# A change to a kernel

A Trainium2 kernel in Tile. Each change is traced through the code before it is run; then its result is given, and at the end why.

## The inputs

From the reference program:

~~~python
D_MODEL = 1024
BATCH = 1
SEQ = 512
DEPTH = 1
D_SC = 512
SC_KERNEL = 3
D_POOL = 512
POOL_WINDOWS = (2, 4, 8, 16)
N_POOL_GROUPS = 4
POOL_GROUP = D_POOL // N_POOL_GROUPS
POOL_OUT_GROUP = D_MODEL // N_POOL_GROUPS
D_CONF = 512
CONF_KERNEL = 31
N_DIFF_HEADS = 4
DIFF_HEAD_DIM = 64
D_DIFF_QK = N_DIFF_HEADS * 2 * DIFF_HEAD_DIM
D_DIFF_V = N_DIFF_HEADS * 2 * DIFF_HEAD_DIM
Q_BLOCK = 128
N_BRANCHES = 4
N_IN = 3 * D_SC + D_POOL + 2 * D_CONF + 2 * D_DIFF_QK + D_DIFF_V + N_BRANCHES * D_MODEL
D_FF = 2816
FFN_KERNEL = 3
EPS = 1e-6
_first_inputs = first_inputs
_narrow_inputs = first_inputs
GDN_HEADS = 8
GDN_HEAD_DIM = 64
GDN_WIDTH = GDN_HEADS * GDN_HEAD_DIM
GDN_CONV = 4
GDN_CHUNK = 64
RWKV_HEADS = 8
RWKV_HEAD_DIM = 64
RWKV_WIDTH = RWKV_HEADS * RWKV_HEAD_DIM
DECAY_LORA = 64
ICLR_LORA = 64
GATE_LORA = 160
RWKV_COLS = 3 * RWKV_WIDTH + DECAY_LORA + ICLR_LORA + GATE_LORA
D_IN = 3 * GDN_WIDTH + GDN_WIDTH + 2 * GDN_HEADS + RWKV_COLS + 2 * D_MODEL
def setup_inputs(seed=0):
    out = dict(first_inputs(seed))
    for name, value in second_inputs(seed + 1).items():
        if name != "x":
            out[name + "_2"] = value
    for name, value in third_inputs(seed + 2).items():
        if name != "x":
            out[name + "_3"] = value
    return out
def setup_inputs(seed=0):
    import zlib
    import numpy as np
    out = dict(_drawn_inputs(seed))
    spreads = {}
    factors = {'gla_norm_w_3': 7.984,
     'a_log_f_3': 15.733,
     'd_skip_3': 64.0,
     'conv_b_3': 3.526,
     'dt_bias_f_3': 6.243,
     'dt_bias_b_3': 5.582,
     'a_log_b_3': 6.359,
     'ssm_norm_w_3': 3.505,
     'norm2_w_3': 4.302}
    for name, (base, spread) in spreads.items():
        noise = np.random.default_rng([zlib.crc32(name.encode()), seed]).standard_normal(out[name].shape)
        drawn = base * np.exp(spread * noise) if base else spread * noise
        out[name] = __import__('jax').numpy.asarray(drawn.astype(out[name].dtype))
    for name, factor in factors.items():
        out[name] = (out[name] * factor).astype(out[name].dtype)
    return out
~~~

## The kernel

This version passes the check below. Parts that the changes do not touch are left out, as marked.

~~~python
import numpy as np
from contextlib import ExitStack, contextmanager
import concourse.bass as bass
import concourse.tile as tile
from concourse import mybir
F32 = mybir.dt.float32
F32R = mybir.dt.float32r
I32 = mybir.dt.int32
BF16 = mybir.dt.bfloat16
AF = mybir.ActivationFunctionType
ALU = mybir.AluOpType
AX = mybir.AxisListType
PSUM = bass.MemoryType.PSUM
DRAM = bass.MemoryType.DRAM
P = 128
S = 512
EPS = 1e-6
PIECE = 8
HP = 4000
# ... lines 20 to 26 left out
class Params:
    def __init__(self):
        self.parts, self.at, self.n = [], {}, 0
    def add(self, name, arr):
# ... lines 31 to 33 left out
        self.at[name] = (self.n, arr.shape[1])
        self.parts.append(arr)
        self.n += arr.shape[1]
def at(rows, p0):
# ... lines 38 to 42 left out
def prep(i, only=(1, 2, 3)):
# ... lines 44 to 51 left out
    p.add("conv_3", i["conv_w_3"][0].reshape(4, 24, P).transpose(2, 1, 0))
    p.add("conv_b_3", vec(i["conv_b_3"][0]))
# ... lines 54 to 80 left out
    p.add("mu_2", np.concatenate([vec(mu[:1792]), at(mu[1792:, None], 0)], 1))
    p.add("a_log_2", at(i["a_log_2"][0][:, None], 64))
    p.add("dt_bias_2", at(i["dt_bias_2"][0][:, None], 64))
# ... lines 84 to 88 left out
    for n in ("dt_bias", "a_log"):
        p.add(n + "_3", at(np.concatenate([i[n + "_f_3"][0], i[n + "_b_3"][0]])[:, None], 64))
# ... lines 91 to 95 left out
    wi = i["w_in_3"][0]
    pk3[:, :16], pk3[:, 32:48], pk3[:, 64:] = wi[:, 3072:3088], wi[:, 3088:3104], wi[:, 8224:8288]
    names = {
        1: ("w_in", "sc_out", "conf_out", "diff_out", "w_o", "ffn_up", "ffn_down"),
        2: ("w_in_2", "w_branch_rwkv_2", "w_branch_gdn_2", "w_out_2", "w_ffn_in_2", "w_ffn_out_2"),
        3: ("w_in_3", "w_pa_3", "w_pb_3", "w_out_3", "w_gate_3", "w_up_3", "w_down_3"),
    }
    W = {n: i[n][0] for b in only for n in names[b]}
# ... lines 104 to 131 left out
    c.add("gla", np.concatenate([m.astype(f) for m in lv] + [2 * (s_ == t_).astype(f)], 1))
    return {
        "x": channels(i["x"][0]),
        "ctx": channels(i["ctx_3"][0]),
        "rs16": np.ascontiguousarray(rs16),
        "gup": np.concatenate([at(i["gla_up_f_3"][0], 0)[:32], at(i["gla_up_b_3"][0], 0)[:32]], 0),
        "w": np.zeros((-(-nb // PIECE), P, PIECE * P), np.float32),
        "wa": np.concatenate([ada_cols(i["w_ada_2"][0]), ada_cols(i["w_ada_3"][0])], 1),
        "lora": lora,
        "par": np.concatenate(p.parts, 1),
        "con": np.concatenate(c.parts, 1),
    }, p, c, W
def stream(w, order, W):
# ... lines 145 to 151 stand in the diff
        nc = self.nc
        self.V, self.A, self.G, self.T = nc.vector, nc.scalar, nc.gpsimd, nc.tensor
        self.base = ctx.enter_context(tc.tile_pool(name="base", bufs=1))
        self.mm = ctx.enter_context(tc.tile_pool(name="mm", bufs=1, space=PSUM))
        self.dr = ctx.enter_context(tc.tile_pool(name="dr", bufs=1, space=DRAM))
        self.uid = 0
        self.phases, self.bg = [], []
        self.order, self.pieces, self.loaded = [], {}, 0
        self.par = self.new([P, p.n], tag="par")
        nc.sync.dma_start(self.par, ap["par"])
        self.con = self.new([P, c.n], tag="con")
        self.V.tensor_scalar(self.par[:, :p.halved], self.par[:, :p.halved], 0.5, None, op0=ALU.mult)
# ... lines 164 to 169 left out
    def new(self, shape, dt=F32, tag="t", bufs=None, pool=None):
        self.uid += 1
        kw = {} if bufs is None else {"bufs": bufs}
        return (pool or self.base).tile(list(shape), dt, tag=tag, name=f"{tag}{self.uid}", **kw)
    @contextmanager
    def phase(self, banks=None, **tags):
        self.uid += 1
        with ExitStack() as ctx:
            sb = ctx.enter_context(self.tc.tile_pool(name=f"sb{self.uid}", bufs=1, reuse_waits="tile"))
            ps = None
            if banks:
                ps = ctx.enter_context(self.tc.tile_pool(name=f"ps{self.uid}", bufs=1, space=PSUM, reuse_waits="tile"))
            self.phases.append((sb, ps, tags, banks or {}))
            yield
            self.phases.pop()
    def tile(self, tag, n=S, dt=F32):
        for sb, _, tags, _ in reversed(self.phases):
            if tag in tags:
                bufs, width = tags[tag] if isinstance(tags[tag], tuple) else (tags[tag], S)
                return self.new([P, width], dt, tag=tag, bufs=bufs, pool=sb)[:, :n]
        raise KeyError(tag)
    def bank(self, tag, n=S):
        if tag == "mm":
            return self.new([P, n], F32, tag=tag, bufs=3, pool=self.mm)
        for _, ps, _, banks in reversed(self.phases):
# ... lines 195 to 197 left out
    def ring(self, dt=F32R):
        return self.new([P, S], dt, tag="h", bufs=16)
    def first(self, n=HP):
        return self.tc.high_priority(offset=n)
    def run(self, *gens):
        gens = list(gens)
        while gens:
            for g in list(gens):
                if next(g, self) is self:
                    gens.remove(g)
    busy = 0
    def tick(self):
        if not self.busy:
            return
        for g in list(self.bg):
            if next(g, self) is self:
                self.bg.remove(g)
    def q(self, name, j=None, n=1):
        a, m = self.p.at[name]
        return self.par[:, a:a + m] if j is None else self.par[:, a + j:a + j + n]
    def k(self, name):
        a, m = self.c.at[name]
        return self.con[:, a:a + m]
    def ada(self, which, c, ctx=False, chain=None):
        n = c.shape[2]
        s, th = [self.new([P, 8, n], tag="adas", bufs=2) for _ in range(2)]
        half = chain.t(8 * n).rearrange("p (k n) -> p k n", n=n)
        self.V.tensor_scalar(half, c, 0.5, None, op0=ALU.mult)
        self.A.activation(th, half, AF.Tanh)
        self.V.scalar_tensor_tensor(s, th, 1.0, half, op0=ALU.add, op1=ALU.mult)
# ... lines 228 to 230 left out
        for o in range(6):
            acc = [self.tile("ac", 1024) for _ in range(2 if ctx and o < 2 else 1)]
            for k in range(8):
                raw = self.tile("wa", 1024)
                at = ((which * 6 + o) * 8 + k) * 1024
                self.nc.sync.dma_start(raw, self.ap["wa"][:, at:at + 1024])
                for m, a in enumerate(acc):
# ... lines 238 to 243 left out
            for m, a in enumerate(acc):
# ... lines 245 to 251 left out
    def load(self, n):
        n = min(n, self.ap["w"].shape[0])
        while self.loaded < n:
            i = self.loaded
            with self.first():
# ... lines 257 to 264 left out
    def take(self, blocks):
        out = []
        for b in blocks:
            i, j = divmod(len(self.order), PIECE)
            self.load(i + 1)
            self.order.append(b)
            out.append([a[:, j * P:(j + 1) * P] for a in self.pieces[i]])
# ... lines 272 to 277 left out
    def product(self, ps, w, x, n=slice(0, S)):
        last = len(w) - 1
        for k, (wh, wl) in enumerate(w):
# ... lines 281 to 283 left out
    def lin(self, x, name, col, row=0, xc=None, n=S):
        self.tick()
        out = self.bank("mm")[:, :n]
        outc = self.bank("mm")[:, :256] if xc else None
        if xc is None:
            for k in range(len(x[0])):
                w = self.take([(name, row + P * k, col)])
                self.ahead()
                (wh, wl), last = w[0], len(x[0]) - 1
                self.T.matmul(out, lhsT=wh, rhs=x[0][k], start=k == 0, stop=False)
                self.T.matmul(out, lhsT=wh, rhs=x[1][k], start=False, stop=False)
                self.T.matmul(out, lhsT=wl, rhs=x[0][k], start=False, stop=k == last)
            return out
        w = self.take([(name, row + P * k, col) for k in range(len(x[0]))])
        self.product(outc, w, xc, slice(0, 256))
        self.product(out, w, x)
        self.ahead()
        return out, outc
    def lins(self, x, *what):
        ps = [self.bank("mm") for _ in what]
        w = [self.take([(name, P * k, col) for k in range(len(x[0]))]) for name, col in what]
        for n in HALVES:
            for p, ws in zip(ps, w):
                self.product(p, ws, x, n)
            yield n, ps
        self.ahead()
    def tokens(self, x, outs, name, col, xc=None, outs_c=()):
        self.tick()
        blocks = []
        at = len(self.order)
        self.take([(name, P * k, col + P * e) for k in range(8) for e in range(2)])
        for i in range(8):
            a, j = divmod(at + 2 * i, PIECE)
            blocks.append([half[:, j * P:(j + 2) * P] for half in self.pieces[a]])
        for y, os in ((x, outs), (xc, outs_c)):
            for tt, o in enumerate(os):
# ... lines 320 to 326 left out
                with self.first():
                    self.A.activation(o, ps, AF.Copy)
        self.ahead()
    def rms(self, c, X, g, shift=None, n=S, ring=None):
        r = Rms(c)
        for k, x in enumerate(X):
            r.add(x, k, slice(0, n))
        h = self.rings(ring)
        r.into(h, X, g, shift, slice(0, n))
        return h
    def rings(self, ring=None):
        h = [], []
        for _ in range(8):
            for x in h:
                x.append(ring() if ring else self.ring())
        return h
    def split(self, dst, src, alloc):
        hi, lo = alloc(), alloc()
        self.A.activation(hi, src, AF.Copy)
        self.V.tensor_tensor(lo, src, hi.bitcast(F32), op=ALU.subtract)
        dst[0].append(hi)
        dst[1].append(lo)
# ... lines 349 to 352 left out
    def ffn(self, h, up, down, mid, out):
        m = {}
        def ups(a, b):
            for j in range(a, b):
                if j % 11 == 0:
                    m[j // 11] = [], []
                if j:
                    g, u = [self.lin(h, *w) for w in up(j)]
                else:
                    (_, (g, u)), _ = self.lins(h, *up(j))
                self.split(m[j // 11], mid(j, g, u), lambda: self.tile("p", dt=F32R))
# ... lines 364 to 366 left out
        for o in range(8):
            out(o, self.lin(m[0], down, P * o), slice(0, S))
            self.tick()
        ups(11 + FFN_HEAD, 22)
        for o in range(7):
            out(o, self.lin(m[1], down, P * o, 11 * P), slice(0, S), True)
# ... lines 373 to 375 left out
        ps = self.bank("mm")
# ... lines 377 to 381 left out
class Rms:
    def __init__(self, c, scale=None):
        self.c, self.acc, self.seen, self.scale = c, c.t(), set(), scale
    def add(self, x, k, n):
        z = self.c.z
        kw = {} if self.scale is None else {"scale": self.scale[:, k:k + 1]}
# ... lines 388 to 396 left out
        ps = self.c.bank(m)
# ... lines 398 to 401 left out
    def rsqrt(self, v):
        z, V = self.c.z, self.c.z.V
        y, a = [z.new([P, v.shape[1]], tag="nw", bufs=12) for _ in range(2)]
        V.tensor_scalar(y.bitcast(I32), v.bitcast(I32), 1, None, op0=ALU.logical_shift_right)
        V.tensor_scalar(y.bitcast(I32), y.bitcast(I32), -1, 0x5f3759df, op0=ALU.mult, op1=ALU.add)
        for _ in range(3):
# ... lines 408 to 416 left out
        ps = self.c.bank(w * P)
        z.T.matmul(ps, lhsT=z.ones, rhs=d, start=True, stop=True)
        return ps
    def rstd(self, n, inner=None):
# ... lines 421 to 423 left out
        if inner is None:
# ... lines 425 to 430 left out
    def into(self, h, X, g, shift, n, r=None):
        z = self.c.z
        r = self.spread(self.rstd(n) if r is None else r)
        for k in range(8):
# ... lines 435 to 437 left out
            if shift is None:
                z.A.activation(hi, t, AF.Copy)
                z.V.tensor_tensor(lo, t, hi.bitcast(F32), op=ALU.subtract)
            else:
                z.A.activation(hi, t, AF.Identity, bias=shift[:, k:k + 1])
                z.V.scalar_tensor_tensor(lo, t, shift[:, k:k + 1], hi.bitcast(F32), op0=ALU.add, op1=ALU.subtract)
class Chain:
    def __init__(self, z, sb, ps):
        self.z, self.sb, self.ps = z, sb, ps
# ... lines 447 to 449 left out
        return self.z.new([P, n], tag="sm" + self.sb, bufs=8)
    def bank(self, n=S):
        return self.z.bank(self.ps)[:, :n]
    def rstd(self, ss, n, eps=None):
        r = self.t(ss.shape[1])
        self.z.A.activation(r, ss, AF.Ln, scale=1.0 / n, bias=self.z.eps if eps is None else eps)
        self.z.A.activation(r, r, AF.Exp, scale=-0.5)
        return r
    def sumsq(self, tiles, mat=None, n=S):
        ps = self.bank(n)
        for k, x in enumerate(tiles):
            sq = self.t(n)
            self.z.A.activation(sq, x, AF.Square)
            self.z.T.matmul(ps, lhsT=mat if mat is not None else self.z.ones, rhs=sq, start=k == 0,
                            stop=k == len(tiles) - 1)
        return ps
    def softplus(self, x, bias, rows, n=S):
        V, A = self.z.V, self.z.A
        add, mult = ALU.add, ALU.mult
        a, b = rows
        y, e, d, s = [self.t(n)[a:b] for _ in range(4)]
        V.tensor_scalar(y, x, bias, None, op0=add)
        A.activation(e, y, AF.Abs)
        A.activation(e, e, AF.Exp, scale=-1.0)
        V.tensor_scalar(d, e, 2.0, None, op0=add)
        V.reciprocal(d, d)
        V.tensor_tensor(e, e, d, op=mult)
        V.tensor_tensor(s, e, e, op=mult)
# ... lines 478 to 480 left out
        V.scalar_tensor_tensor(d, d, 1.0, e, op0=add, op1=mult)
        V.tensor_scalar(y, y, 0.0, None, op0=ALU.max)
        V.scalar_tensor_tensor(y, d, 2.0, y, op0=mult, op1=add)
        return y
    def transposes(self, src, dst=None, n=4, scale=1.0):
        ps = self.bank()
        for c in range(n):
            self.z.T.transpose(ps[:, c * P:(c + 1) * P], src[:, c * P:(c + 1) * P], self.z.ident)
        if dst is None:
            dst = self.t(n * P)
        ps = ps[:, :n * P]
        self.z.A.activation(dst, ps if len(dst.shape) == 2 else ps.rearrange("p (c n) -> p c n", c=n) if len(dst.shape) == 3 else
                             ps.rearrange("p (c e n) -> p c e n", c=n, e=2), AF.Copy, scale=scale)
        return dst
    def pair(self):
        t = self.z.tile("c" + self.sb, 1024).rearrange("p (c n) -> p c n", c=4)
        two = lambda i: t[:, i].rearrange("p (x n) -> p x n", n=64)[:, 0:4:3]
        u = t.rearrange("p c (x n) -> p c x n", n=64)[:, :, 0:4:3]
        return t, u, t[:, :, 64:192], two
# ... lines 500 to 507 left out
    def invert(self, Lt, out):
        z, V, A, T = self.z, self.z.V, self.z.A, self.z.T
        quad = lambda x: x.rearrange("p (u n) -> p u n", u=4)
        Tt, Ti = self.t(), self.t()
        out.append(Tt)
        bc = lambda x, n: x.unsqueeze(1).to_broadcast([P, 4, n])
        V.tensor_tensor(quad(Tt), quad(Lt), bc(z.k("m1"), P), op=ALU.mult)
        V.tensor_tensor(quad(Tt), bc(z.ident, P), quad(Tt), op=ALU.subtract)
        self.transposes(Tt, Ti)
        yield
        odd = lambda x, b: x.rearrange("p (g two b) -> p g two b", two=2, b=b)[:, :, 1, :]
        for b in (2, 4, 8, 16, 32):
            half = Ti.rearrange("p (g two b) -> p g two b", two=2, b=b)[:, :, 0, :]
# ... lines 521 to 525 left out
            for u in range(4):
                T.matmul(ps[:n, 64 * u:64 * u + 64].rearrange("p (g b) -> p g b", b=b), lhsT=low[:, u * n:u * n + n],
                         rhs=half[:, u * per:(u + 1) * per], start=True, stop=True)
# ... lines 529 to 548 left out
        ps = self.bank(256)
# ... lines 550 to 555 left out
        ps = self.bank(256)
# ... lines 557 to 561 left out
def load_x(z, src, tag):
    X = [z.tile(tag) for _ in range(8)]
# ... lines 564 to 570 left out
def begin(z, src, which):
    with z.phase({"aux": 4}, x=8, f=8, wa=(2, 1024), ac=(3, 1024)):
        X = load_x(z, src, "x")
# ... lines 574 to 590 left out
def modulation(z, which):
    V = z.V
    mod = z.new([P, 64], tag=f"mod{which}")
# ... lines 594 to 601 left out
    z.mod = mod
def tail(z, m, src, dst, which, after):
    V, mult, add = z.V, ALU.mult, ALU.add
    s = f"_{which}" if which > 1 else ""
    with z.phase({"aux": 2}, x=8, p=34, f=9, wa=(2, 1024), ac=(2, 1024)):
        c = Chain(z, "f", "aux")
        X = load_x(z, src, "x")
# ... lines 609 to 620 left out
        for n, ps in z.lins(m, (w, 768), (w, 896)):
# ... lines 622 to 631 left out
        def out(o, ps, n, last=False):
# ... lines 633 to 645 left out
            with z.first(2 * HP):
                if own:
                    by = r1.rstd(n)
# ... lines 649 to 655 left out
            if own:
                by = r1.spread(by)
# ... lines 658 to 667 left out
def silu_conv(z, c, ps, w, n):
    a, th = c.t(), c.t()
    z.A.activation(a, ps, AF.Copy, scale=w[:, n - 1:n])
    conv(z, a, ps, w, n)
    z.A.activation(th, a, AF.Tanh)
    z.V.scalar_tensor_tensor(a, th, 1.0, a, op0=ALU.add, op1=ALU.mult)
    return a
def gated(z, h, x, gate, y):
    th = z.tile("f")
    g = z.lin(h, *gate)
    with z.first():
        z.A.activation(th, g, AF.Tanh, scale=0.5)
    return th, z.lin(x, *y)
def aside(z, ps, dst, o, silu=False):
    t = z.tile("t")
    with z.first():
        z.A.activation(t, ps, AF.Tanh, scale=0.5)
        if silu:
            z.V.scalar_tensor_tensor(t, t, 1.0, ps, op0=ALU.add, op1=ALU.mult)
    z.nc.sync.dma_start(dst[:, o * S:o * S + S], t)
def first(z, h):
    V, A, T = z.V, z.A, z.T
    mult, add, sub = ALU.mult, ALU.add, ALU.subtract
    with z.phase({"aux": 1, "sc": 2, "tp": 1, "o": 1}, qk=12, d=4, p=24, cv=8, f=6, a=6):
# ... lines 692 to 695 left out
        ps = f.bank(2)
        T.matmul(ps, lhsT=z.ones[:64], rhs=pr[:64], start=True, stop=True)
# ... lines 698 to 708 left out
        (_, two), _ = z.lins(h, *(("w_in", 3072 + P * j) for j in range(2)))
# ... lines 710 to 716 left out
        for half in range(2):
            z.tokens(h, [v[:, half * 256:half * 256 + 256] for v in vt], "w_in", 4096 + 256 * half)
        diff = []
        for hd in range(4):
            ops = z.bank("o")
            for i in range(4):
# ... lines 723 to 745 left out
                at = ac.t()
# ... lines 747 to 756 left out
        for j in range(4):
            a = z.lin(h, "w_in", 2048 + P * j)
            g = z.lin(h, "w_in", 2560 + P * j)
            th, o = z.tile("cv"), z.tile("cv")
# ... lines 761 to 781 left out
        def branch(x, at, w):
            pooled = w == "pool_w"
            for o in range(8):
# ... lines 785 to 787 left out
                th, y = gated(z, h, part, ("w_in", at + P * o), y)
# ... lines 789 to 818 left out
        ps = f.bank()
# ... lines 820 to 822 left out
        A.activation(mu, ps, AF.Copy, scale=1.0 / 512)
# ... lines 824 to 826 left out
        for j in range(4):
# ... lines 828 to 830 left out
            th = f.t()
            A.activation(th, s, AF.Tanh)
            V.scalar_tensor_tensor(s, th, 1.0, s, op0=add, op1=mult)
            z.split(conf, s, p)
        branch(conf, 6656, "conf_out")
        dd = [], []
        for o in diff:
            z.split(dd, o, p)
        branch(dd, 7680, "diff_out")
        m = [], []
        for o in range(8):
            z.split(m, acc[o], z.ring)
# ... lines 843 to 848 left out
        z.A.activation(b, u, AF.Copy, scale=w[:, 2:3])
        conv(z, b, u, w, 3)
        z.V.tensor_tensor(a, a, b, op=ALU.mult)
        return a
    return mid
def second(z, h):
    V, A, T = z.V, z.A, z.T
    mult, add, sub = ALU.mult, ALU.add, ALU.subtract
    ch = lambda x: x.rearrange("p (c n) -> p c n", c=4)
    gt = z.new([P, 16 * S], tag="gt", pool=z.dr)
    yo = z.new([P, 8 * S], tag="yo", pool=z.dr)
    if True:
        with z.phase({"r": 3, "g": 2}, fr=6, fg=8, q=4, ra=12, ga=10, vz=(1, 1024), cra=(2, 1024), cga=(2, 1024), lw=(2, 384), mra=(6, 256), mga=(6, 256), t=1):
            omu = z.new([P, 15], tag="omu")
            V.tensor_scalar(omu, z.q("mu_2"), -1.0, 1.0, op0=mult, op1=add)
            def mix(ps, j, tag, rows=slice(0, P)):
                o = z.tile(tag)
                with z.first():
# ... lines 867 to 870 left out
            (_, two), _ = z.lins(h, ("w_in_2", 3600), ("w_in_2", 3728))
            wa = mix(two[0], 12, "q")
            A.activation(wa[:64], wa[:64], AF.Tanh)
            g1 = mix(two[1], 13, "q")
            pk = z.lin(h, "pk_2", 0)
            g2 = mix(pk, 14, "q", slice(0, 32))
            for g, n in ((g1, P), (g2, 32)):
                A.activation(g[:n], g[:n], AF.Tanh, scale=0.5)
                V.tensor_scalar(g[:n], g[:n], 0.5, 0.5, op0=mult, op1=add)
            c = Chain(z, "ga", "g")
            rows = c.t()
            V.memset(rows, 0.0)
            A.activation(rows[32:40], pk[32:40], AF.Tanh, scale=0.5)
# ... lines 884 to 895 left out
            gd = z.new([8, S], tag="gd", pool=z.dr)
            z.nc.gpsimd.dma_start(gd, rows[:8])
            tok = ch(c.transposes(rows, z.tile("q")))
            def lins(j):
                rkv = [mix(z.lin(h, "w_in_2", 2064 + 512 * m + P * j), j + 4 * m, "fr") for m in range(3)]
                qkv = []
                for m in range(3):
                    ps = z.lin(h, "w_in_2", 512 * m + P * j)
                    with z.first():
                        qkv.append(silu_conv(z, Chain(z, "fg", "g"), ps, z.q("conv_gdn_2", 4 * (j + 4 * m), 4), 4))
                ps = z.lin(h, "w_in_2", 1536 + P * j)
                zz = z.tile("fg")
                with z.first():
                    A.activation(zz, ps, AF.Tanh, scale=0.5)
                    V.scalar_tensor_tensor(zz, zz, 1.0, ps, op0=add, op1=mult)
                return rkv, qkv, zz
            vz = z.tile("vz", 1024).rearrange("p (c n) -> p c n", c=4)
            V.memset(vz[:, :, 64:192], 0.0)
            gates = iter(range(16))
            now = lins(0)
            for j in range(4):
                rkv, qkv, zz = now
                z.run(rwkv(z, j, rkv, wa, g1, g2, vz, yo), gdn(z, j, qkv, zz, gd, tok, yo))
                if j < 3:
                    now = lins(j + 1)
                for _, o in zip(range((2, 2, 2, 10)[j]), gates):
                    aside(z, z.lin(h, "w_in_2", (4912 + P * o if o < 8 else 3888 + P * (o - 8))), gt, o)
        with z.phase(None, f=8, acc=8, ys=16):
            acc = []
            yr, yg = ([], []), ([], [])
            for k in range(8):
                t = z.tile("f")
                z.nc.sync.dma_start(t, yo[:, k * S:k * S + S])
                z.split(yr if k < 4 else yg, t, lambda: z.tile("ys", dt=F32R))
            def gate(o):
                th = z.tile("f")
                z.nc.sync.dma_start(th, gt[:, o * S:o * S + S])
                return th
            for o in range(8):
                th = gate(o)
                t = z.tile("acc")
                V.scalar_tensor_tensor(t, th, 1.0, z.lin(yr, "w_branch_rwkv_2", P * o), op0=add, op1=mult)
                acc.append(t)
            m = [], []
            for o in range(8):
                th = gate(8 + o)
                V.scalar_tensor_tensor(th, th, 1.0, z.lin(yg, "w_branch_gdn_2", P * o), op0=add, op1=mult)
                V.tensor_tensor(acc[o], acc[o], th, op=add)
            for o in range(8):
                z.split(m, acc[o], z.ring)
# ... lines 946 to 949 left out
        z.V.tensor_tensor(a, a, u, op=ALU.mult)
# ... lines 951 to 955 left out
def rwkv(z, j, rkv, wa, g1, g2, vz, out):
    V, A, T = z.V, z.A, z.T
    mult, add, sub = ALU.mult, ALU.add, ALU.subtract
# ... lines 959 to 963 left out
    ps = c.bank()
    T.matmul(ps, lhsT=lw[:64, :P], rhs=wa[:64], start=True, stop=True)
    ld = c.t()
    A.activation(ld, ps, AF.Tanh, scale=0.5, bias=z.q("w0_2", j))
    V.tensor_scalar(ld, ld, 1.0, -0.5 * float(np.exp(-0.5)), op0=add, op1=mult)
    ps = c.bank()
    T.matmul(ps, lhsT=lw[64:, :P], rhs=wa[64:], start=True, stop=True)
    a = c.t()
    A.activation(a, ps, AF.Tanh, scale=0.5, bias=z.q("a0_2", j))
    yield
    ps = c.bank()
    T.matmul(ps, lhsT=lw[:, P:2 * P], rhs=g1, start=True, stop=False)
    T.matmul(ps, lhsT=lw[:32, 2 * P:], rhs=g2[:32], start=False, stop=True)
# ... lines 977 to 979 left out
    A.activation(kk, k, AF.Copy, scale=z.q("k_k_2", j))
    rn = c.rstd(c.sumsq([kk], z.bd64), 1)
    V.tensor_tensor(kk, kk, rn, op=mult)
# ... lines 983 to 985 left out
    V.scalar_tensor_tensor(k, u, 1.0, k, op0=add, op1=mult)
    V.tensor_scalar(a, a, 0.5, 0.5, op0=mult, op1=add)
    V.tensor_tensor(a, a, kk, op=mult)
    V.scalar_tensor_tensor(u, r, z.q("r_k_2", j), k, op0=mult, op1=mult)
    ps = c.bank()
    T.matmul(ps, lhsT=z.bd64, rhs=u, start=True, stop=True)
    bonus = c.t()
    V.tensor_tensor(bonus, ps, v, op=mult)
# ... lines 994 to 996 left out
    em, mid, scal = [c.small(4) for _ in range(3)]
    V.tensor_copy(mid, ch(cm)[:, :, 63])
    A.activation(em, mid, AF.Exp)
    V.tensor_tensor(ch(cm), ch(cm), mid.unsqueeze(2).to_broadcast([P, 4, P]), op=sub)
    V.tensor_tensor(ld, cm, ld, op=sub)
    A.activation(ld, ld, AF.Exp)
    V.tensor_tensor(kk, kk, ld, op=mult)
    yield
    A.activation(e, cm, AF.Exp, scale=-1.0)
    V.tensor_tensor(a, a, e, op=mult)
    V.tensor_tensor(k, k, e, op=mult)
    A.activation(cm, cm, AF.Exp)
    V.tensor_tensor(r, r, cm, op=mult)
    V.tensor_tensor(scal[:, :3], ch(cm)[:, :3, 127], em[:, 1:], op=mult)
    yield
    at, bt, kt, rt = kk, a, k, r
# ... lines 1013 to 1015 left out
        ps = c.bank()
# ... lines 1017 to 1021 left out
        V.tensor_tensor(ch(o), ch(ps), mask, op=mult)
        return o
    Tt, Lt = [], []
    for e in range(2):
        Lt.append(scores(e, bt, at, stm))
        yield
    inv = [c.invert(x, Tt) for x in Lt]
    for g_ in inv:
        next(g_)
# ... lines 1031 to 1033 left out
    ak = [ch(scores(e, kt, at, stm)) for e in range(2)]
    yield
    ps = c.bank()
# ... lines 1037 to 1040 left out
    R, gv, atok, _ = c.pair()
    A.activation(gv, ps.rearrange("p (c e n) -> p c e n", c=4, e=2), AF.Copy, scale=-1.0)
    yield
    c.transposes(at, atok, scale=-1.0)
    btok, ktok = [ch(c.transposes(x)) for x in (bt, kt)]
    while inv:
        for g_ in list(inv):
            if next(g_, z) is z:
# ... lines 1049 to 1051 left out
    UW, _, W, U = c.pair()
    for _, ps, x in c.solve(Tt, R, UW):
# ... lines 1054 to 1060 left out
        ps = c.bank()
# ... lines 1062 to 1069 left out
    ps = c.bank()
# ... lines 1071 to 1076 left out
    ps = c.bank()
# ... lines 1078 to 1080 left out
    two = lambda x: x.unsqueeze(1).to_broadcast([P, 2, P])
    V.tensor_tensor(ch(Kb)[:, 1:3], ch(ps)[:, 1:3], two(z.bd64), op=mult)
    V.tensor_tensor(ch(Kb)[:, 1:3], ch(Kb)[:, 1:3], two(z.ident), op=add)
# ... lines 1084 to 1086 left out
        ps = c.bank(P)
        T.matmul(ps, lhsT=Kb[:, n], rhs=Sv[:, n.start - P:n.start], start=True, stop=True)
        V.scalar_tensor_tensor(Sv[:, n], ps, scal[:, i:i + 1], Sv[:, n], op0=mult, op1=add)
        yield
    ps = c.bank()
# ... lines 1092 to 1096 left out
    ps = c.bank()
    T.matmul(ps, lhsT=z.bd64, rhs=Y, start=True, stop=True)
# ... lines 1099 to 1103 left out
    V.tensor_tensor(Y, Y, g, op=mult)
    z.nc.sync.dma_start(out[:, j * S:j * S + S], Y)
    yield
def gdn(z, j, qkv, zz, gd, tok, out):
    V, A, T = z.V, z.A, z.T
    mult, add, sub = ALU.mult, ALU.add, ALU.subtract
    ch = lambda x: x.rearrange("p (c n) -> p c n", c=4)
    c = Chain(z, "ga", "g")
# ... lines 1112 to 1114 left out
        V.scalar_tensor_tensor(x, x, s, rn, op0=mult, op1=mult)
# ... lines 1116 to 1118 left out
    by = lambda a, hd: tok[:, :, a + hd:a + hd + 1].to_broadcast([P, 4, 64])
    Tt, at, inv = [], [], []
    for e in range(2):
        hd = 2 * j + e
        rows = slice(64 * e, 64 * e + 64)
        gb = c.t()
        z.nc.gpsimd.dma_start(gb, gd[hd].partition_broadcast(P))
        A.activation(egb[rows], gb[rows], AF.Exp)
        V.tensor_tensor(ch(gb), ch(gb), tok[:, :, hd:hd + 1].to_broadcast([P, 4, P]), op=sub)
        V.tensor_scalar(gb, gb, 0.0, None, op0=ALU.min)
        A.activation(gb, gb, AF.Exp)
        V.tensor_tensor(ch(gb), ch(gb), inc, op=mult)
        yield
        ps = c.bank()
# ... lines 1133 to 1136 left out
        for i in range(4):
            n = slice(P * i, P * i + P)
            V.scalar_tensor_tensor(l[:, n], ps[:, n], tok[:, i, 32 + hd:33 + hd], gb[:, n], op0=mult, op1=mult)
        ps = c.bank()
# ... lines 1141 to 1143 left out
        V.tensor_tensor(gb, ps, gb, op=mult)
        at.append(ch(gb))
        inv.append(c.invert(l, Tt))
        next(inv[-1])
        yield
    ktok = ch(c.transposes(k))
    R, vtok, ke, _ = c.pair()
    c.transposes(v, vtok)
    V.tensor_tensor(q, q, egb, op=mult)
    for e in range(2):
        o = slice(64 * e, 64 * e + 64)
        V.tensor_tensor(ke[:, :, o], ktok[:, :, o], by(64, 2 * j + e), op=mult)
        V.tensor_tensor(ktok[:, :, o], ktok[:, :, o], by(96, 2 * j + e), op=mult)
    yield
    while inv:
        for g_ in list(inv):
            if next(g_, z) is z:
# ... lines 1161 to 1163 left out
    UW, _, W, U = c.pair()
    for a, ps, x in c.solve(Tt, R, UW):
# ... lines 1166 to 1171 left out
    for e in range(2):
        ps = c.bank()
        o, x = slice(64 * e, 64 * e + 64), slice(64 - 64 * e, P - 64 * e)
        for i in range(4):
            T.matmul(ps[:, i * P:i * P + P], lhsT=UW[:, i, P * e:P * e + P], rhs=at[e][:, i], start=True, stop=True)
# ... lines 1177 to 1179 left out
    ps = c.bank()
# ... lines 1181 to 1184 left out
    ps = c.bank()
# ... lines 1186 to 1192 left out
        ps = c.bank(P)
        T.matmul(ps, lhsT=Kb[:, n], rhs=Sv[:, b], start=True, stop=True)
# ... lines 1195 to 1197 left out
    ps = c.bank()
    for i in range(1, 4):
        n = slice(i * P, i * P + P)
        T.matmul(ps[:, n], lhsT=Sv[:, n.start - P:n.start], rhs=q[:, n], start=True, stop=True)
    V.tensor_tensor(Y[:, P:], Y[:, P:], ps[:, P:], op=add)
    yield
    rn = c.rstd(c.sumsq([Y], z.bd64), 64)
    V.scalar_tensor_tensor(Y, Y, z.q("onorm_2"), rn, op0=mult, op1=mult)
    V.tensor_tensor(Y, Y, zz, op=mult)
    z.nc.sync.dma_start(out[:, (4 + j) * S:(5 + j) * S], Y)
    yield
def third(z, h):
    V, A, T = z.V, z.A, z.T
    mult, add, sub = ALU.mult, ALU.add, ALU.subtract
    half = lambda tag: (lambda: z.tile(tag, 256, F32R))
# ... lines 1213 to 1233 stand in the diff
                for k in range(4):
                    x = c.t()
                    z.nc.sync.dma_start(x, z.ap["ctx"][:, k * S:k * S + S])
# ... lines 1237 to 1243 stand in the diff
                    kp, kpc = z.lin(h, "w_in_3", 512 + P * j, xc=hc)
                    k, kc, q = z.tile("kq"), z.tile("u", 256), z.tile("kq")
                    with z.first():
                        A.activation(k, kp, AF.Copy)
                        A.activation(kc, kpc, AF.Copy)
                    qp = z.lin(h, "w_in_3", P * j)
                    with z.first():
                        A.activation(q, qp, AF.Copy, scale=128 ** -0.5)
                    vt = [z.tile("v") for _ in range(3)]
                    v = [vt[i // 2][:, i % 2 * 256:i % 2 * 256 + 256] for i in range(6)]
                    z.tokens(h, v[:4], "w_in_3", 1024 + 256 * j, hc, v[4:])
                    rg = []
                    for e in range(2):
                        ps = z.lin(h, "w_in_3", 2048 + 256 * j + P * e)
                        t = z.tile("rg")
                        with z.first():
                            A.activation(t, ps, AF.Tanh, scale=0.5)
                            V.scalar_tensor_tensor(t, t, 1.0, ps, op0=add, op1=mult)
                        rg.append(t)
                    return k, kc, q, v[:4], v[4:], rg
                rows = []
                now = lins(0)
                z.run(ssd_rows(z, c, lr, lrc, rows))
                for j in range(4):
                    z.run(gla(z, c, j, *now, lr, lrc, gup, yd))
                    if j < 3:
                        now = lins(j + 1)
# ... lines 1271 to 1282 stand in the diff
                        t = z.tile("t")
                        z.nc.sync.dma_start(t, yd[:, k * S:k * S + S])
                        z.split(y2, t, z.ring)
                    for o in range(8):
                        th = z.tile("t")
                        z.nc.sync.dma_start(th, ga[:, o * S:o * S + S])
                        V.scalar_tensor_tensor(th, th, 1.0, z.lin(y2, "w_pa_3", P * o), op0=add, op1=mult)
                        z.nc.sync.dma_start(acca[:, o * S:o * S + S], th)
                ssd_end(z, h, j, last, zz, ob)
    with z.phase(None, x=6, ys=32, f=6):
        y = [], []
        for k in range(16):
            t = z.tile("x")
            z.nc.sync.dma_start(t, ob[:, k * S:k * S + S])
            z.split(y, t, lambda: z.tile("ys", dt=F32R))
        for o in range(8):
            g, a = z.tile("f"), z.tile("f")
            z.nc.sync.dma_start(g, gb[:, o * S:o * S + S])
            z.nc.sync.dma_start(a, acca[:, o * S:o * S + S])
            V.scalar_tensor_tensor(g, g, 1.0, z.lin(y, "w_pb_3", P * o), op0=add, op1=mult)
            V.tensor_tensor(a, a, g, op=add)
            z.split(m, a, z.ring)
    return m
def third_mid(z, c):
    def mid(j, g, u):
        a = c.t()
        z.A.activation(a, g, AF.Tanh, scale=0.5)
        z.V.scalar_tensor_tensor(a, a, 1.0, g, op0=ALU.add, op1=ALU.mult)
        z.V.tensor_tensor(a, a, u, op=ALU.mult)
        return a
    return mid
def gla(z, c, j, k, kc, q, v, vc, rg, lr, lrc, gup, out):
    V, A, T = z.V, z.A, z.T
    mult, add, sub = ALU.mult, ALU.add, ALU.subtract
    ch = lambda x: x.rearrange("p (c n) -> p c n", n=P)
    ISC = 1.0 / 16
    def gate(d, x, n):
        ps = c.bank(n)
        T.matmul(ps, lhsT=gup[32 * d:32 * d + 16, P * j:P * j + P], rhs=x[32 * d:32 * d + 16], start=True, stop=True)
        y, e = c.t(n), c.t(n)
        A.activation(y, ps, AF.Identity, bias=z.q(("gla_bias_f_3", "gla_bias_b_3")[d], j))
        A.activation(e, y, AF.Abs)
        A.activation(e, e, AF.Exp, scale=-1.0)
        A.activation(e, e, AF.Ln, bias=1.0)
        V.scalar_tensor_tensor(y, y, 0.0, e, op0=ALU.min, op1=sub)
        return y
    b, states = [], []
    for d in range(2):
# ... lines 1331 to 1336 left out
        V.tensor_tensor(dec, end.to_broadcast([P, 256]), s, op=sub)
        A.activation(dec, dec, AF.Exp, scale=ISC)
        V.tensor_tensor(dec, dec, kc, op=mult)
        kt = c.transposes(dec, n=2)
        ps = c.bank(256)
        for i in range(2):
            T.matmul(ps, lhsT=kt[:, i * P:i * P + P], rhs=vc[i], start=i == 0, stop=i == 1)
        st = z.tile("gs", 256)
# ... lines 1345 to 1349 left out
        b.append(s)
        e = c.t()
        last = ch(s)[:, :, 0 if d else P - 1]
        V.tensor_tensor(ch(e), last.unsqueeze(2).to_broadcast([P, 4, P]), ch(s), op=sub)
        A.activation(e, e, AF.Exp, scale=ISC)
        V.tensor_tensor(e, e, k, op=mult)
        kt = ch(c.transposes(e))
        eb = c.small(4)
        A.activation(eb, last, AF.Exp, scale=ISC)
        ss = {}
        for n, i in enumerate((3, 2, 1, 0) if d else range(4)):
            ss[i] = st
            if n < 3:
                ps = c.bank(256)
                T.matmul(ps, lhsT=kt[:, i], rhs=v[i], start=True, stop=True)
                new = z.tile("gs", 256)
                V.scalar_tensor_tensor(new, st, eb[:, i:i + 1], ps, op0=mult, op1=add)
                st = new
        states.append(ss)
# ... lines 1369 to 1371 left out
        b.append(e)
# ... lines 1373 to 1375 left out
    small = z.bank("two", 2 * S)
# ... lines 1377 to 1380 left out
    at = c.t()
    for lev, w in enumerate((64, 32, 16, 8, 4, 2, 1, 0)):
        if w:
            cut = lambda x, s: x.rearrange("p (g two b) -> p g two b", two=2, b=w)[:, :, s, :]
# ... lines 1385 to 1396 left out
        if w >= 32:
# ... lines 1398 to 1403 left out
            if w == 32:
                A.activation(at, big, AF.Copy)
                at = ch(at)
        else:
            for a in range(0, S, 32):
                i, p0 = divmod(a, P)
                col = i % 2 * 192 + (lev - 2) * 32
                T.matmul(small[i // 2][p0:p0 + 32, col:col + 32], lhsT=ek[:, a:a + 32], rhs=eq[:, a:a + 32],
                         start=True, stop=True)
        yield
    for i in range(2):
# ... lines 1415 to 1420 left out
        for p0 in range(0, P, 32):
            rows = slice(p0, p0 + 32)
            V.tensor_tensor(at[rows, 2 * i:2 * i + 2, rows], m[rows, :, :32], m[rows, :, 64:96], op=add)
    yield
    os = z.bank("two", 2 * S)
    os = [os[:, :S], os[:, S:]]
    for m in range(2):
        o = os[m]
        cs = slice(m * P, m * P + P)
        for i in range(4):
            n = slice(i * P, i * P + P)
            T.matmul(o[:, n], lhsT=v[i][:, cs], rhs=at[:, i], start=True, stop=False)
# ... lines 1433 to 1435 left out
    for m in range(2):
        t = c.t()
        V.scalar_tensor_tensor(t, os[m], z.q("gla_norm_3", m), r, op0=mult, op1=mult)
        V.tensor_tensor(t, t, rg[m], op=mult)
        z.nc.sync.dma_start(out[:, (2 * j + m) * S:(2 * j + m + 1) * S], t)
    yield
def ssd_rows(z, ck, pk, pkc, out):
    V, A, T = z.V, z.A, z.T
    mult, add, sub = ALU.mult, ALU.add, ALU.subtract
    R = slice(64, P)
# ... lines 1446 to 1449 left out
    def sums(x, n, m):
        c = ck.t(n)
        off, tot = [z.new([P, 32], tag="off", bufs=4)[:, :n // 16] for _ in range(2)]
# ... lines 1453 to 1500 left out
    wt = bytoken(w, 4, "wt3")
    cum, ecum = z.new([64, S], tag="cum", pool=z.dr), z.new([64, S], tag="ecum", pool=z.dr)
    z.nc.gpsimd.dma_start(cum, c[R])
    e = ck.t()
    A.activation(e[R], c[R], AF.Exp)
    z.nc.gpsimd.dma_start(ecum, e[R])
    le = ck.small(4)
    for rows, x in ends(e, P):
        V.tensor_copy(le[rows], x)
    led = z.new([64, 4], tag="led", pool=z.dr)
    z.nc.gpsimd.dma_start(led, le[R])
    leb = z.new([P, 64, 4], tag="leb")
# ... lines 1513 to 1545 stand in the diff
    X = [xs[:, j * S:j * S + S] for j in range(4)]
    acc = None
    for j in range(4):
        t = z.tile("t")
        if g < ZG:
            z.nc.sync.dma_start(t, gate[:, (4 * g + j) * S:(4 * g + j + 1) * S])
        else:
            ps = z.lin(h, "w_in_3", 3104 + 512 * g + P * j)
            with z.first():
                A.activation(t, ps, AF.Tanh, scale=0.5)
                V.scalar_tensor_tensor(t, t, 1.0, ps, op0=ALU.add, op1=ALU.mult)
        V.tensor_tensor(X[j], X[j], t, op=ALU.mult)
        sq = c.t()
        A.activation(sq, X[j], AF.Square)
        if acc is not None:
# ... lines 1561 to 1565 left out
    for j in range(4):
        V.scalar_tensor_tensor(X[j], X[j], z.q("ssm_norm_3", 4 * g + j), r, op0=ALU.mult, op1=ALU.mult)
        z.nc.sync.dma_start(dst[:, (4 * g + j) * S:(4 * g + j + 1) * S], X[j])
def ssd(z, g, cols, rows):
# ... lines 1570 to 1572 left out
    B, C, xs, Bc, xc = cols
# ... lines 1574 to 1577 left out
    X = [xs[:, j * S:j * S + S] for j in range(4)]
    def bytoken(tiles, n):
        out = []
        for i in range(n):
# ... lines 1582 to 1586 left out
            out.append(o)
        return out
    Bt, xt = ch(G.transposes(B)), bytoken(X, 4)
    Bct, xct = c.transposes(Bc, n=2), bytoken(xc, 2)
# ... lines 1591 to 1611 left out
    for i in range(4):
        n = slice(i * P, i * P + P)
        T.matmul(ps[:, n], lhsT=B[:, n], rhs=C[:, n], start=True, stop=True)
    cb = []
    for n in ("incl", "inclT"):
        t = G.t()
        V.tensor_tensor(ch(t), ch(ps), z.k(n).unsqueeze(1).to_broadcast([P, 4, P]), op=mult)
        cb.append(t)
    for j in range(4):
        A.activation(X[j], X[j], AF.Copy, scale=z.q("d_skip_3", 4 * g + j))
    for j in range(4):
        M, ts = {}, []
        for d in range(2):
            for e in range(2):
# ... lines 1626 to 1628 left out
                for i in range(4):
                    n = slice(i * P, i * P + P)
                    A.activation(m[:, n], m[:, n], AF.Relu, scale=-1.0, bias=tok[:, i, 64 + r:65 + r])
# ... lines 1632 to 1637 left out
            for i in range(4):
                n = slice(i * P, i * P + P)
                T.matmul(ps[:, n], lhsT=states[d][i][:, j * P:j * P + P], rhs=C[:, n], start=True, stop=True)
# ... lines 1641 to 1645 left out
            ts.append(t)
# ... lines 1647 to 1656 left out
def whole(z, out, blocks=(1, 2, 3)):
    src = z.ap["x"]
    z.mod = None
    h = begin(z, src, blocks[0])
    for n, w in enumerate(blocks):
        m = (first, second, third)[w - 1](z, h)
        last = n == len(blocks) - 1
        dst = out if last else z.new([P, 8 * S], tag=f"x{w}", pool=z.dr)
        h = tail(z, m, src, dst, w, None if last else w + 1)
        src = dst
def kernel(**inputs):
# ... lines 1668 to 1675 left out
    with tile.TileContext(nc) as tc:
        with ExitStack() as ctx:
            z = K(ctx, tc, ap, p, c)
# ... lines 1679 to 1683 left out
~~~

## The check

Each version is built for the chip and then run in the instruction-level simulator with its race detector on. The run must end, and the outputs must be finite and agree with the reference within bounds. A version can fail by a data race, a semaphore race, a deadlock, NaN or inf, wrong values, a read of memory that it has not written, or a refusal by the build. The simulator fills memory that was never written with NaN and refuses most reads of bytes that still belong to an earlier tile. Tile gives a tile its slot at its first write; tiles of one tag take their slots in the order in which the code first writes them, while other ready work may be reordered; a deadlock over slots is found when the kernel is built.

## Change 1, to the kernel above

~~~diff
--- before.py
+++ after.py
@@ -145,7 +145,7 @@
     for n, (name, row, col) in enumerate(order):
         w[n // PIECE, :, n % PIECE * P:(n % PIECE + 1) * P] = W[name][row:row + P, col:col + P]
 FFN_HEAD = 2
-FILL, ZG = (4, 4, 4, 99), 4
+FILL, CG, ZG = (4, 4, 4, 99), 2, 0
 class K:
     def __init__(self, ctx, tc, ap, p, c):
         self.tc, self.nc, self.ap, self.p, self.c = tc, tc.nc, ap, p, c
@@ -1213,21 +1213,30 @@
     acca, ga, gb = [z.new([P, 8 * S], tag=n, pool=z.dr) for n in ("acca", "ga", "gb")]
     ob = z.new([P, 16 * S], tag="ob", pool=z.dr)
     yd = z.new([P, 8 * S], tag="yd", pool=z.dr)
-    zz = z.new([P, 4 * ZG * S], tag="zz", pool=z.dr)
-    todo = iter([(8288 + P * o, ga, o) for o in range(8)] + [(9312 + P * o, gb, o) for o in range(8)] +
-                [(3104 + P * o, zz, o, True) for o in range(4 * ZG)])
+    zz, cd, xd = [z.new([P, max(n, 1) * S], tag=a, pool=z.dr) for a, n in (("zz", 4 * ZG), ("cd", 6 * CG), ("xd", 5 * CG))]
+    hc = []
+    def later():
+        for dst, col in ((ga, 8288), (gb, 9312)):
+            for o in range(8):
+                yield lambda: aside(z, z.lin(h, "w_in_3", col + P * o), dst, o)
+        for g in range(CG):
+            for o in range(6):
+                yield lambda: ssd_col(z, h, hc, g, o, cd, xd)
+        for o in range(4 * ZG):
+            yield lambda: aside(z, z.lin(h, "w_in_3", 3104 + P * o), zz, o, True)
+    todo = later()
     def fill(n):
-        for _, (col, *to) in zip(range(n), todo):
-            aside(z, z.lin(h, "w_in_3", col), *to)
+        for _, f in zip(range(n), todo):
+            f()
     m = [], []
     with z.phase(hc=(16, 256), u=(8, 256)):
         if True:
-            with z.phase({"two": 1, "a": 3}, o=4, kq=4, v=6, rg=4, a=15, gs=(9, 256), t=2):
+            with z.phase({"two": 1, "a": 3}, o=4, kq=4, v=6, rg=4, a=15, gs=(9, 256), t=4):
                 c = Chain(z, "a", "a")
-                (col, *to), (col2, *to2) = next(todo), next(todo)
-                (_, two), _ = z.lins(h, ("w_in_3", col), ("w_in_3", col2))
-                aside(z, two[0], *to)
-                aside(z, two[1], *to2)
+                (_, two), _ = z.lins(h, ("w_in_3", 8288), ("w_in_3", 8288 + P))
+                for o in range(2):
+                    next(todo)
+                    aside(z, two[o], ga, o)
                 gup = z.tile("o")
                 z.nc.sync.dma_start(gup[:64], z.ap["gup"])
                 ctx = []
@@ -1237,7 +1246,7 @@
                     ctx += [x[:, :256], x[:, 256:]]
                 lr, lrc = z.tile("o"), z.tile("o")[:, :256]
                 A.activation(lr, z.lin(h, "pk_3", 0), AF.Copy)
-                hc = z.rms(c, ctx, z.mod[:, 56:64], z.mod[:, 48:56], 256, half("hc"))
+                hc += z.rms(c, ctx, z.mod[:, 56:64], z.mod[:, 48:56], 256, half("hc"))
                 fill(2)
                 A.activation(lrc, z.lin(hc, "pkc_3", 0, n=256), AF.Copy)
                 def lins(j):
@@ -1271,12 +1280,12 @@
                     fill(FILL[j])
         with z.phase({"s": 5}, xs=(2, 4 * S), c=5, g=9, st=8, e=8, s=6, t=3):
             last = None
-            new = ssd_cols(z, h, hc, 0)
+            new = ssd_cols(z, h, hc, 0, cd, xd)
             for j in range(4):
                 ssd(z, j, new, rows)
                 last = new[2]
                 if j < 3:
-                    new = ssd_cols(z, h, hc, j + 1)
+                    new = ssd_cols(z, h, hc, j + 1, cd, xd)
                 else:
                     y2 = [], []
                     for k in range(8):
@@ -1513,33 +1522,46 @@
     z.nc.gpsimd.dma_start(leb, led.partition_broadcast(P))
     out += [tok.rearrange("p (c n) -> p c n", n=P), wt, wc, cum, ecum, leb]
     yield
-def ssd_cols(z, h, hc, g):
+def conv4(z, ps, o, th, j, row):
     V, A = z.V, z.A
-    def conv4(ps, o, th, j, row):
-        w = z.q("conv_3", 4 * j, 4)
-        with z.first():
-            A.activation(o, ps, AF.Identity, scale=w[:, 2:3], bias=z.q("conv_b_3", j))
-            oo, xx = [a.rearrange("p (r n) -> p r n", n=row) for a in (o, ps)]
-            for tap, by in ((0, -2), (1, -1), (3, 1)):
-                to = slice(max(0, -by), row - max(0, by))
-                of = slice(max(0, by), row - max(0, -by))
-                V.scalar_tensor_tensor(oo[:, :, to], xx[:, :, of], w[:, tap:tap + 1], oo[:, :, to],
-                                       op0=ALU.mult, op1=ALU.add)
-            A.activation(th, o, AF.Tanh)
-            V.scalar_tensor_tensor(o, th, 1.0, o, op0=ALU.add, op1=ALU.mult)
-        return o
-    one = lambda ps, j, o=None: conv4(ps, z.tile("c") if o is None else o, z.tile("c"), j, 64)
-    two = lambda ps, j: conv4(ps, z.tile("u", 256), z.tile("u", 256), j, 256)
-    ps, psc = z.lin(h, "w_in_3", 7200 + P * g, xc=hc)
-    B, Bc = one(ps, 16 + g), two(psc, 16 + g)
-    C = one(z.lin(h, "w_in_3", 7712 + P * g), 20 + g)
-    xs = z.tile("xs", 4 * S)
-    xc = []
-    for j in range(4):
-        ps, psc = z.lin(h, "w_in_3", 5152 + 512 * g + P * j, xc=hc)
-        one(ps, 4 * g + j, xs[:, j * S:j * S + S])
-        xc.append(two(psc, 4 * g + j))
-    return B, C, xs, Bc, xc
+    w = z.q("conv_3", 4 * j, 4)
+    with z.first():
+        A.activation(o, ps, AF.Identity, scale=w[:, 2:3], bias=z.q("conv_b_3", j))
+        oo, xx = [a.rearrange("p (r n) -> p r n", n=row) for a in (o, ps)]
+        for tap, by in ((0, -2), (1, -1), (3, 1)):
+            to = slice(max(0, -by), row - max(0, by))
+            of = slice(max(0, by), row - max(0, -by))
+            V.scalar_tensor_tensor(oo[:, :, to], xx[:, :, of], w[:, tap:tap + 1], oo[:, :, to],
+                                   op0=ALU.mult, op1=ALU.add)
+        A.activation(th, o, AF.Tanh)
+        V.scalar_tensor_tensor(o, th, 1.0, o, op0=ALU.add, op1=ALU.mult)
+    return o
+def ssd_at(g, o):
+    return ((7200 + P * g, 16 + g), (7712 + P * g, 20 + g))[o] if o < 2 else (5152 + 512 * g + P * (o - 2), 4 * g + o - 2)
+def ssd_col(z, h, hc, g, o, cd, xd):
+    col, j = ssd_at(g, o)
+    ps = z.lin(h, "w_in_3", col, xc=None if o == 1 else hc)
+    for ps, dst, row, n, at in ((ps if o == 1 else ps[0], cd, 64, S, 6 * g + o), (ps[1], xd, 256, 256, 5 * g + max(o - 1, 0))):
+        if n < S and o == 1:
+            continue
+        t, th = [z.tile("t", n) for _ in range(2)]
+        z.nc.sync.dma_start(dst[:, at * n:at * n + n], conv4(z, ps, t, th, j, row))
+def ssd_cols(z, h, hc, g, cd, xd):
+    xs, b, c = z.tile("xs", 4 * S), z.tile("c"), z.tile("c")
+    outs = [b, c] + [xs[:, j * S:j * S + S] for j in range(4)]
+    ctx = [z.tile("u", 256) for _ in range(5)]
+    if g < CG:
+        for o, t in enumerate(outs):
+            z.nc.sync.dma_start(t, cd[:, (6 * g + o) * S:(6 * g + o + 1) * S])
+        for o, t in enumerate(ctx):
+            z.nc.sync.dma_start(t, xd[:, (5 * g + o) * 256:(5 * g + o + 1) * 256])
+    for o in range(6 if g >= CG else 0):
+        col, j = ssd_at(g, o)
+        ps = z.lin(h, "w_in_3", col, xc=None if o == 1 else hc)
+        conv4(z, ps if o == 1 else ps[0], outs[o], z.tile("c"), j, 64)
+        if o != 1:
+            conv4(z, ps[1], ctx[max(o - 1, 0)], z.tile("u", 256), j, 256)
+    return b, c, xs, ctx[0], ctx[1:]
 def ssd_end(z, h, g, xs, gate, dst):
     V, A = z.V, z.A
     c = Chain(z, "s", "s")
~~~

### Trace

1. The diff, hunk by hunk.
- Hunk 1: adds `CG = 2`; `ZG` goes from 4 to 0.
- Hunk 2: DRAM tiles `zz` [P, 512], `cd` [P, 12·512], `xd` [P, 10·512]; `hc = []`; `todo` becomes the generator `later()` of lambdas; tag `t` in the GLA phase goes from 2 to 4 slots; the first two `ga` columns are written out.
- Hunk 3: `hc = z.rms(...)` becomes `hc += z.rms(...)`.
- Hunk 4: `ssd_cols` receives `cd, xd`.
- Hunk 5: `conv4` is lifted out; new `ssd_at` and `ssd_col` (tag `t`, bank `mm`, stores to `cd`, `xd`); `ssd_cols` loads groups 0 and 1 by DMA, computes groups 2 and 3, and makes its tiles in a new order (tags `xs`, `c`, `u`).

2. Do the lambdas bind the right values? `fill` runs `f()` right after `zip` draws it, while the generator is suspended, so `o`, `col`, `dst`, `g` hold the values of that yield. The two bare `next(todo)` calls discard items ga 0 and 1, which `aside(z, two[o], ga, o)` covers with columns 8288 and 8288+128. `zip(range(n), todo)` draws from `range` first, so no item is lost.

3. Which items run when? There are 16 + 12 + 0 = 28 items. Two go at the start, `fill(2)` takes 2, and `FILL` takes 4, 4, 4, then the remaining 12. Items 1 to 16 are the `ga` and `gb` columns, so the 12 `ssd_col` calls run in `fill(99)` at j = 3, inside the GLA phase, unless left-out lines call `fill` as well. All are traced before the second phase issues its loads from `cd` and `xd`.

4. Is `hc` filled when used? `rms` returns the tuple from `rings`, two lists. `hc += tuple` extends the list in place to `[hi, lo]`, and `hc` is assigned in `third` itself, so the closure sees it. `lin` tests `if xc` (non-empty, true) and passes it to `product`, and `z.lin(hc, "pkc_3", ...)` indexes `x[0]`, `x[1]`. The first `ssd_col` comes after that line.

5. `ssd_at` against the old columns. o = 0 gives (7200+128g, 16+g), o = 1 gives (7712+128g, 20+g), o = 2..5 give 5152+512g+128(o−2) with j = 4g+o−2. For g = 3, o = 5: 5152+1536+384 = 7072, j = 15, the same as old j = 3.

6. The tuple in `ssd_col`. It is built in full before the loop rebinds `ps`. For o ≠ 1, `ps` is `(out, outc)`, and both picks are right. For o = 1, `ps` is a single access pattern [128, 512] and `ps[1]` is still evaluated: it indexes partition 1. Integer indexing appears elsewhere (`gd[hd]`, on DRAM), and the Bass slicing form `tile[0, :]` takes an integer on the leading axis. The result is skipped by `if n < S and o == 1: continue`, so no instruction carries it. Only an error in the indexing itself could stop the build; this is a small open risk.

7. Offsets in `cd` and `xd`. Writer: `cd` at (6g+o)·512; g = 1, o = 5 ends at 12·512, the tile's width. `xd` at (5g+max(o−1,0))·256: o = 0, 2, 3, 4, 5 give 0, 1, 2, 3, 4; g = 1, o = 5 ends at 2560 of 5120. Reader: `cd` at (6g+o)·512 for six tiles, `xd` at (5g+o)·256 for o = 0..4. The ranges match, and the unwritten upper half of `xd` is never read. `ctx[0]` is Bc, `ctx[1:]` is xc. The stores and loads are on pool tiles, so Tile adds the completion waits; queue order is not relied on.

8. Tag `t` and bank `mm` in `ssd_col`. Each call takes two `mm` banks of three and four `t` tiles of four. `t` is freed after its store, `th` after the last `scalar_tensor_tensor`. Neither waits for a later tile of the tag. `z.tile("t", 256)` is a slice [:, :256]; `conv4` writes, reads and stores only that slice. SBUF grows by two slots, 4096 bytes per partition, in the GLA phase. The total cannot be formed from the printed lines.

9. Tag `u`, 8 slots. Old use per group: 5 outputs plus one temporary at a time. New use for g < 2: five tiles written by DMA. For g ≥ 2: written in the order ctx0, th, ctx1, th, and so on; five stay, each th dies at once. Group g+1's tiles take the 3 free slots, then wait for group g's, whose readers (`transposes(Bc, n=2)`, `bytoken(xc, 2)`) were traced in `ssd(g)` earlier. The `kc` tiles from the GLA phase have their readers in `gla`, also earlier. No release depends on a later write.

10. Tag `c`, 5 slots. For g = 2: write order is b, th, c, th, th, th, th, th. With group 1's B and C still held, the live count is B1, C1, b2, c2, th = 5. It fits. Creation order now differs from write order (b, c made before the first th), but slots come at first write. For g = 0, 1 only b and c are made.

11. Tag `xs`, 2 slots, with `ssd_end`. This needs care: the printed context shows `ssd_end(z, h, j, last, zz, ob)` at the indentation of the loop body, after the `if j < 3` branch. Trip 0: xs0 live, `ssd_cols(1)` takes slot 2, `ssd_end` finishes xs0. Trip 1: xs2 needs xs0's slot, released by the stores of trip 0. Trip 2: xs3 waits on xs1, ended in trip 1. For slots, the loads of `ssd_cols(1)` on the sync queue wait at most for `u` slots freed by `ssd(0)`, which depends on no later sync DMA in trace order.

12. `ZG = 0` switches `ssd_end` to its `else` branch for all four groups. The printed lines: `z.lin(h, "w_in_3", 3104 + 512 * g + P * j)`, Tanh at scale 0.5 into `t`, then (t+1)·ps. The old path used column 3104+128·o with o = 4g+j and the same two operations in `aside(..., silu=True)`. The values agree. ScalarE and VectorE each read one PSUM operand. `h` lives in the 16-slot ring `h`; at j = 3 `z.split(y2, t, z.ring)` allocates from that same ring.

13. Does that ring collide? `h` is 8 hi and 8 lo tiles, all 16 slots of `tag="h", bufs=16`. At j = 3 the `else` branch splits 8 tiles into `y2` through `z.ring`: 16 new tiles, each needing a slot that an `h` tile releases only after its last reader. With ZG = 4 the last reader of `h` was in `ssd_cols(3)`, before `y2`. Now `ssd_end(z, h, 3, ...)`, traced after `y2`, runs four `z.lin(h, ...)` calls. So `y2` waits for those matmuls.

14. Can the late readers be moved ahead of `y2`? Other ready work may be reordered, but these readers need resources ordered behind `y2`. `lin` writes an `mm` bank, and tiles of one tag are first written in code order: the eight `z.lin(y2, "w_pa_3", ...)` banks come first. Those matmuls read `y2`. The cycle: `y2[0][0]` needs an `h` slot; every `h` tile is read by `ssd_end(3)`'s matmuls (k = 0..7, `x[0][k]` and `x[1][k]`); their `mm` bank follows the banks of `lin(y2)`; those need `y2`. No schedule breaks it.

15. Weighing. Indices, closures and the tags `t`, `u`, `c`, `xs` close. The cycle of step 14 is certain on every schedule and rests on printed lines: `ring` with 16 slots, `rings` making 16 tiles, and the position of `ssd_end` after the `y2` branch. Ahead of it could come only the stray `ps[1]` or the 4096 extra bytes of SBUF, both possible and unshown. The forecast is a deadlock over the slots of tag `h`, found when the kernel is built.

Verdict before the run: it deadlocks (chance of passing: 7 in 100).

### Result

The version deadlocked.

~~~text
DeadlockException: Deadlock detected!
Tile wh4406_24389 (needed by I-24391, InstActivation from kernel.py::261) is waiting for a slot of tag 'wh' of pool 'base' (bufs=3); all of that tag's slots are held by wh4282_23761, wh4288_23799, wh4401_24354.
Tile wr4420_24492 (needed by I-24493, InstDMACopy from kernel.py::258) is waiting for a slot of tag 'wr' of pool 'base' (bufs=3); all of that tag's slots are held by wr4405_24387, wr4410_24422, wr4415_24457.
Tile t4383_24319 (needed by I-24320, InstDMACopy from kernel.py::1293) is waiting for a slot of tag 't' of pool 'sb3859' (bufs=3); all of that tag's slots are held by t4374_24301, t4377_24307, t4380_24313.
Tile h4375_24303 (needed by I-24305, InstActivation from kernel.py::345) is waiting for a slot of tag 'h' of pool 'base' (bufs=16); all of that tag's slots are held by h2650_13635, h2651_13636, h2652_13637, h2653_13638, h2654_13639, h2655_13640, h2656_13641, h2657_13642, h2658_13643, h2659_13644, h2660_13645, h2661_13646, h2662_13647, h2663_13648, h2664_13649, h2665_13650.
If the tiles on a line above must be live at the same time, raise bufs= for their tag or give some of them another tag.
  line 1698, in kernel: with tile.TileContext(nc) as tc:
~~~

## Trying a fix

Steps 13 and 14 found this fault: `h4375` is the first `y2` tile, and `h2650` to `h2665` are the 16 held tiles. The lines for `t`, `wr` and `wh` likely follow. A repair must trace `ssd_end` before `y2`, which keeps `ZG = 0`.

~~~diff
--- before.py
+++ after.py
@@ -1287,5 +1287,6 @@
                 if j < 3:
                     new = ssd_cols(z, h, hc, j + 1, cd, xd)
-                else:
+                ssd_end(z, h, j, last, zz, ob)
+                if j == 3:
                     y2 = [], []
                     for k in range(8):
@@ -1298,5 +1299,4 @@
                         V.scalar_tensor_tensor(th, th, 1.0, z.lin(y2, "w_pa_3", P * o), op0=add, op1=mult)
                         z.nc.sync.dma_start(acca[:, o * S:o * S + S], th)
-                ssd_end(z, h, j, last, zz, ob)
     with z.phase(None, x=6, ys=32, f=6):
         y = [], []
~~~

The four gate products of the last group now take their `mm` banks and `t` slots before `y2`, so all readers of `h` can finish and free its 16 slots. For j below 3 the order is unchanged, and `last` is already set. No tile is added. Left over are what the deadlock may have hidden: the never-written `zz`, and the values and races of the new `cd` and `xd` path. Chance of passing: 85 in 100.

The patched version passed the check.

The pass confirms that the patched version builds and that its values agree; it was not run on a chip. The patch cures the fault for the check and keeps all of change 1, `ZG = 0` included. It is not the only repair, so "must" above is too strict: a separate tag for the `y2` tiles, if SBUF has room for it, would also remove their wait on `h`. It gives up an overlap: the `y2` loads now take `t` slots after the last `ssd_end`, whose fourth gate tile waits for a multiplication with `X[0]`, so the `w_pa_3` products can no longer run ahead of the last `ssd` results.

## Why change 1 failed

When tiles hold every slot of a tag, the next tile of that tag can be written only after the last reader of one of them has run. Here every tile in the ring `h` had a reader in the last `ssd_end`, queued behind `y2`. This comes from `bufs=16` in `ring` and the order in which Tile keeps the first writes of a tag. In the kernel before the change, `ZG` at 4 sent every `ssd_end` to its DMA branch, so `ssd_cols` for group 3 read `h` last, ahead of `y2`.

On a chip. The build stops while the instructions are being ordered, so no program exists and nothing reaches a chip.

The trace in hindsight. The forecast was right. Step 13 decided it, and step 14 closed the cycle through tag `mm`. The message lists no `mm` wait; it shows `wh` and `wr` instead, likely a second path of the same cycle through left-out lines of `load`.

Step 8 is false in "Each call takes two `mm` banks of three and four `t` tiles of four": the o = 1 call takes one bank and two tiles.

Steps 9, 10 and 11 rested partly on left-out lines of `ssd`.

The patched version keeps both the stray `ps[1]` and `t=4`, so neither stops the build; those two doubts are settled.

To carry over. When a change adds or moves a reader of tiles that fill every slot of a tag, be it only through a constant that switches a branch, find the new last reader of those tiles. Check whether a new tile of that tag is written earlier in the code and whether the late reader is queued behind that tile's consumers.
